# A change to a kernel

A Trainium2 kernel in Tile. Each change is traced through the code before it is run; then its result is given, and at the end why.

## The inputs

From the reference program:

~~~python
D_MODEL = 1024
BATCH = 1
SEQ = 512
DEPTH = 1
GRID_W = 64
CTX_LEN = 256
N_HEADS = 8
N_KV_HEADS = 2
HEAD_DIM = 128
ATTN_DIM = N_HEADS * HEAD_DIM
KV_DIM = N_KV_HEADS * HEAD_DIM
Q_BLOCK = 128
ROPE_THETA = 10000.0
ROPE_AXIS_DIM = HEAD_DIM // 2
SSM_DIM = 512
SSM_GROUP = 16
N_SSM_GROUPS = SSM_DIM // SSM_GROUP
SSM_STATE = 64
N_DIRECTIONS = 2
DT_MIN = 1e-3
DT_MAX = 1e-1
N_BRANCHES = 2
Q_END = ATTN_DIM
K_END = Q_END + KV_DIM
V_END = K_END + KV_DIM
U_END = V_END + SSM_DIM
D_IN = U_END + N_BRANCHES * D_MODEL
D_FF = 2816
CONV_W = 3
N_MOD = 6
EPS = 1e-6
kernel_name = 'hybrid_s5_gqa_convffn_dit_prefix'
~~~

The reference program's inputs, by name, type and shape:

~~~text
x: float32 [1, 512, 1024]
c: float32 [1, 1024]
ctx: float32 [1, 256, 1024]
c_ctx: float32 [1024]
w_mod: float32 [1, 1024, 6144]
b_mod: float32 [1, 6144]
norm1_w: float32 [1, 1024]
norm2_w: float32 [1, 1024]
w_in: float32 [1, 1024, 4096]
q_norm_w: float32 [1, 128]
k_norm_w: float32 [1, 128]
w_attn_br: float32 [1, 1024, 1024]
ssm_lambda_re: float32 [1, 2, 32, 64]
ssm_lambda_im: float32 [1, 2, 32, 64]
ssm_log_dt: float32 [1, 2, 32]
ssm_b_re: float32 [1, 2, 32, 64, 16]
ssm_b_im: float32 [1, 2, 32, 64, 16]
ssm_c_re: float32 [1, 2, 32, 16, 64]
ssm_c_im: float32 [1, 2, 32, 16, 64]
ssm_d: float32 [1, 512]
w_glu: float32 [1, 512, 2048]
w_out: float32 [1, 1024, 1024]
w_up: float32 [1, 1024, 5632]
conv_w: float32 [1, 3, 5632]
conv_b: float32 [1, 5632]
w_down: float32 [1, 2816, 1024]
final_norm_w: float32 [1024]
~~~

## The kernel

This version passes the check below.

~~~python
import math
from contextlib import ExitStack
import concourse.bass as bass
import concourse.tile as tile
from concourse import mybir
from concourse._compat import with_exitstack
from concourse.tile_scheduler import get_on_chip_tiles_written_by_instruction
F32 = mybir.dt.float32
F32R = mybir.dt.float32r
I32 = mybir.dt.int32
AF = mybir.ActivationFunctionType
OP = mybir.AluOpType
AX = mybir.AxisListType
D = 1024
KT = 8
L = 512
LC = 256
HEADS = 8
KVH = 2
HD = 128
REP = HEADS // KVH
NKEY = LC + L
NJ = 22
EPS = 1e-6
WR = 3
LOADS = "xxwcw"
WU_V = ()
DISC_V = 0
CADD = 0
PSA = ()
PSG = ()
GSG = ()
GAG = ()
BLK_IN = 1
BLK_OUT = 2
NGS = 8
MODJ = 3
PO2 = 2
PO3 = 0
PAB2 = 2
CBH = 0
CBV = 0
TA = (8, 8)
XN_V = (8, 8)
WAB_V = ()
WO_V = (1, 3, 5, 7)
MODS_ATT = [[0], [1], [2], [3], [], [], [], []]
MODS_MRG = [[4], [5], [], [], [], [], [], []]
NP = 7
NPT = 2
QN = 1
NGA = 8
FILL = [[("glu", 2 * i), ("glu", 2 * i + 1)] for i in range(4)] + [[]] * 4
K_ORDER = (0, 1, 2, 3, 4, 5, 6, 7)
MAGIC = 12582912.0
TWO_PI = 2.0 * math.pi
TWO_PI_LO = 6.283185005187988
PI_LO = 3.1415925025939941
C1 = 6.28125
C2 = 0.0019350051879882812
C3 = TWO_PI - C1 - C2
PV_BMOD, PV_N1, PV_N2, PV_FN = 0, 48, 56, 64
PV_QK, PV_C, PV_CW, PV_CB = 72, 74, 90, 222
PV_N = 266
CS_ID, CS_KA, CS_KB = 0, 128, 128 + 104
CS_E = 128 + 104 + 128
CS_N = CS_E + 32
SEC = 208
@with_exitstack
def hybrid_layer_kernel(ctx: ExitStack, tc: tile.TileContext, io, out):
    nc = tc.nc
    V, A, G, T, S = nc.vector, nc.scalar, nc.gpsimd, nc.tensor, nc.sync
    sb = ctx.enter_context(tc.tile_pool(name="sb", bufs=1))
    phase = ExitStack()
    scr = phase.enter_context(tc.tile_pool(name="ssm", bufs=1))
    def tz(shape, tag, bufs=1, dt=F32):
        return tl(shape, tag, bufs, dt, scr)
    pp = ctx.enter_context(tc.tile_pool(name="pp", bufs=1, space=bass.MemoryType.PSUM))
    def tl(shape, tag, bufs=1, dt=F32, pool=None):
        return (pool or sb).tile([128] + list(shape), dt, tag=tag, name=tag, bufs=bufs)
    def t2(n=512):
        return tl([n], "tg", 4)
    SLOTS = {"x8": 2, "h8": 4, "c8": 2, "y8": 1, "w8": 2, "g12": 2, "k12": 1}
    def k8(tag, shape, dt=F32):
        return tl(shape, tag, SLOTS[tag], dt)
    def rows(tag, dt=F32R, alloc=k8):
        t = [alloc(tag, [4, 512], dt) for _ in range(2)]
        return [t[i // 4][:, i % 4] for i in range(8)]
    def bank(name="ps", tag="a"):
        return pp.tile([128, 512], F32, tag=tag, name=name, bufs=2)
    acts = {"load": None, "run": []}
    def nosync(ins, prev):
        tc.add_manual_dep(ins, prev.name, mybir.DependencyInfo(mybir.DependencyClass.NoSync, mybir.DependencyReason.DATA),
                          reason="order")
    def table(name):
        i = A.preload_act_table_set(name).ins
        for p in acts["run"]:
            nosync(i, p)
        acts["load"], acts["run"] = i, [i]
    def act(*a, **k):
        i = A.activation(*a, **k).ins
        nosync(i, acts["load"])
        acts["run"].append(i)
    def bank2(name="ps2"):
        return pp.tile([128, 2, 512], F32, tag="s", name=name, bufs=2)
    def f(x):
        return x.bitcast(F32)
    last = [None]
    def mm(ps, l, r, start, stop):
        last[0] = T.matmul(ps, l, r, start=start, stop=stop).ins
    def mm3(ps, l, r, start, stop):
        mm(ps, l[0], r[0], start, False)
        mm(ps, l[1], r[0], False, False)
        mm(ps, l[0], r[1], False, stop)
    def split(src, hi, lo, eng=V):
        A.copy(hi, src)
        eng.tensor_tensor(lo, src, f(hi), op=OP.subtract)
    def weight(src, shape, eng=G, to=None):
        h, l = to or (tl(shape, "wh", 2, F32R), tl(shape, "wl", 2, F32R))
        n, c = (shape[0], shape[1]) if len(shape) > 1 else (1, shape[0])
        step = max(1, 512 // c)
        for i in range(0, n, step):
            m = min(step, n - i)
            pieces = (src, h, l) if len(shape) == 1 else (src[:, i:i + m], h[:, i:i + m], l[:, i:i + m])
            r = tl([m, c] if len(shape) > 1 else [c], "wr", WR)
            S.dma_start(r, pieces[0])
            split(r, pieces[1], pieces[2], eng)
        return h, l
    def ap_of(base, dims, part=None):
        return bass.AP(tensor=base.tensor, offset=base.offset, ap=[base.ap[0]] + dims)
    def in_order():
        seen, last = set(), {}
        for i in list(nc.cur_bb.bb.instructions):
            for t in get_on_chip_tiles_written_by_instruction(i):
                if t.name in seen:
                    continue
                seen.add(t.name)
                p = last.get(t.tag)
                if p is not None and p.name != i.name:
                    nosync(i, p)
                last[t.tag] = i
    pv = tl([PV_N], "pv")
    S.dma_start(pv, io["pv"])
    sp = tz([96], "sp")
    S.dma_start(sp, io["sp"])
    sd = tl([4], "sd")
    cst = tl([CS_N], "cst")
    S.dma_start(cst, io["cst"])
    ident = cst[:, CS_ID:CS_ID + 128]
    ones = tl([128], "ones")
    G.memset(ones, 1.0)
    cc = tl([8], "cc")
    for i, val in enumerate([EPS, 0.5 * math.pi, MAGIC, 1.0, 0.0, 0.0, 1.0]):
        G.memset(cc[:, i:i + 1], val)
    eps, half_pi, magic, pick = cc[:, 0:1], cc[:, 1:2], cc[:, 2:3], cc[:, 3:7]
    wms = {}
    def load_wm():
        k = len(wms)
        if k < KT:
            wms[k] = k8("w8" if k & 2 else "g12", [KT, 256])
            S.dma_start(wms[k], io["wmA"][k])
    x = [None] * 8
    cx = k8("y8", [KT, LC])
    i = 0
    for what in LOADS:
        if what == "x":
            xt = k8("x8", [4, L])
            S.dma_start(xt, io["x"][:, 4 * i:4 * i + 4])
            x[4 * i:4 * i + 4] = [xt[:, j] for j in range(4)]
            i += 1
        elif what == "c":
            S.dma_start(cx, io["ctx"])
            S.dma_start(sd, io["sd"])
        else:
            load_wm()
    table("natural_log_exp_and_others")
    cs = tl([16], "cs")
    cin = pv[:, PV_C:PV_C + 16]
    act(cs, cin, AF.Exp, scale=-1.0)
    V.tensor_scalar(cs, cs, 1.0, None, op0=OP.add)
    V.reciprocal(cs, cs)
    V.tensor_tensor(cs, cs, cin, op=OP.mult)
    def sum_squares(acc, src, i, last, ps):
        if i == 0:
            A.activation(acc, src, AF.Square)
            return
        sq = t2(acc.shape[1])
        A.activation(sq, src, AF.Square)
        if i < last:
            (V if acc.shape[1] == 512 or CADD else G).tensor_tensor(acc, acc, sq, op=OP.add)
        else:
            mm(ps, ones, acc, True, False)
            mm(ps, ones, sq, False, True)
    def rstd_of(ps, n, dst, scale, b):
        act(dst, ps, AF.Ln, scale=scale, bias=b)
        act(dst, dst, AF.Exp, scale=-0.5)
    def rstd_first(src, n):
        ps = bank("n1", "b")[:, :n]
        acc = tz([n], "ts", 2)
        for k in range(KT):
            sum_squares(acc, src(k), k, KT - 1, ps)
        rs = tz([n], "st", 2)
        rstd_of(ps, n, rs, 1.0 / D, eps)
        return rs
    rs_x = rstd_first(lambda k: x[k], L)
    rs_c = rstd_first(lambda k: cx[:, k], LC)
    sc1b = tl([8], "sc1b")
    V.tensor_scalar(sc1b, pv[:, PV_BMOD + 8:PV_BMOD + 16], 1.0, None, op0=OP.add)
    am = tl([KT, 2], "am")
    shm = tl([KT, 2], "shm")
    hh, hl = rows("h8"), rows("h8")
    ch, cl = k8("c8", [KT, LC], F32R), k8("c8", [KT, LC], F32R)
    csp = tz([KT, 32], "tp", 2)
    G.memset(csp, 0.0)
    V.tensor_copy(csp[:, :, 0:2], cs.rearrange("p (j m) -> p j m", m=2))
    turned = []
    def mod1(k):
        ps = bank("mod")
        for j in range(KT):
            c = 32 * (j % 4)
            i = T.matmul(ps[c:c + 32, 0:256], csp[:, j], wms[k][:, j], start=j < 4, stop=j >= 4, tile_position=(0, c)).ins
            if j == (MODJ if k > 1 else 0) and turned:
                nosync(i, turned.pop())
        row = tz([256], "gt", 2)
        V.tensor_copy(row, ps[:, 0:256])
        for v in range(2):
            i = T.matmul(ps[:, 256 + 2 * v:258 + 2 * v], row[:, 128 * v:128 * v + 128], cst[:, CS_E:CS_E + 2],
                         start=True, stop=True).ins
        turned.append(i)
        finish(k, ps[:, 256:258], ps[:, 258:260])
    def finish(k, sh, sc):
        V.scalar_tensor_tensor(am[:, k], sc, sc1b[:, k:k + 1],
                               pv[:, PV_N1 + k:PV_N1 + k + 1].to_broadcast([128, 2]), op0=OP.add, op1=OP.mult)
        V.tensor_scalar(shm[:, k], sh, pv[:, PV_BMOD + k:PV_BMOD + k + 1], None, op0=OP.add)
    ul = [bank2("ul") for _ in range(2)]
    uc = [bank("uc", "b") for _ in range(2)]
    for n, k in enumerate(K_ORDER):
        wh, wl = weight(io["wu"][k], [512], V if n in WU_V else G)
        load_wm()
        load_wm()
        mod1(k)
        for src, rs, size, hi, lo, m in ((x[k], rs_x, L, hh[k], hl[k], 0), (cx[:, k], rs_c, LC, ch[:, k], cl[:, k], 1)):
            (V if n < XN_V[m] else G).tensor_tensor(src, src, rs, op=OP.mult)
            A.activation(hi, src, AF.Identity, scale=am[:, k, m:m + 1], bias=shm[:, k, m:m + 1])
            if n < TA[m]:
                A.activation(src, src, AF.Identity, scale=am[:, k, m:m + 1], bias=shm[:, k, m:m + 1])
            else:
                V.tensor_scalar(src, src, am[:, k, m:m + 1], shm[:, k, m:m + 1], op0=OP.mult, op1=OP.add)
            V.tensor_tensor(lo, src, f(hi), op=OP.subtract)
        for s in range(4):
            sl = slice(128 * s, 128 * s + 128)
            w = (wh[:, sl], wl[:, sl])
            mm3(ul[s // 2][:, s % 2], w, (hh[k], hl[k]), n == 0, n == KT - 1)
            mm3(uc[s // 2][:, 256 * (s % 2):256 * (s % 2) + 256], w, (ch[:, k], cl[:, k]),
                n == 0 and s % 2 == 0, n == KT - 1 and s % 2 == 1)
    u = tl([16, 192], "k12")
    dram = ctx.enter_context(tc.tile_pool(name="dram", bufs=1, space=bass.MemoryType.DRAM))
    for s in range(4):
        us = tz([4, 192], "p", 2)
        A.copy(us[:, :, 0:64], uc[s // 2][:, 256 * (s % 2):256 * (s % 2) + 256].rearrange("p (t c) -> p t c", t=4))
        A.copy(us[:, :, 64:192], ul[s // 2][:, s % 2].rearrange("p (c t) -> p t c", t=4))
        ud = dram.tile([128, 4, 192], F32, tag="ud", name="ud", bufs=4)
        S.dma_start(ud, us)
        for t in range(4):
            S.dma_start(u[32 * t:32 * t + 32, 4 * s:4 * s + 4], ud[:, t].rearrange("(k p) c -> p k c", k=4))
    zt = tz([20, 32], "tab", 2)
    zn = []
    def sm(name):
        zn.append(name)
        return zt[:, len(zn) - 1]
    def tt(o, a, b, op, eng=V):
        eng.tensor_tensor(o, a, b, op=op)
    lr, li, ld = sp[:, 0:32], sp[:, 32:64], sp[:, 64:96]
    dtt, ldt, mag, rho, ang = sm("dt"), sm("ldt"), sm("mag"), ld, sm("ang")
    act(dtt, ld, AF.Exp)
    tt(ldt, lr, dtt, OP.mult)
    act(mag, ldt, AF.Exp)
    act(rho, ldt, AF.Exp, scale=4.0)
    tt(ang, li, dtt, OP.mult)
    def wrap(a, r, n):
        V.tensor_scalar(n, a, 1.0 / TWO_PI, MAGIC, op0=OP.mult, op1=OP.add)
        V.tensor_scalar(n, n, MAGIC, None, op0=OP.subtract)
        V.scalar_tensor_tensor(r, n, -C1, a, op0=OP.mult, op1=OP.add)
        V.scalar_tensor_tensor(r, n, -C2, r, op0=OP.mult, op1=OP.add)
        V.scalar_tensor_tensor(r, n, -C3, r, op0=OP.mult, op1=OP.add)
    z1, z2, ang4 = sm("n"), sm("n2"), sm("a4")
    r1, r4 = sm("r1"), sm("r4")
    wrap(ang, r1, z1)
    V.tensor_scalar(r1, r1, PI_LO, -PI_LO, op0=OP.min, op1=OP.max)
    V.tensor_scalar(ang4, ang, 4.0, None, op0=OP.mult)
    wrap(ang4, r4, z2)
    fr, fhi, flo = sm("fr"), sm("fhi"), sm("flo")
    V.tensor_scalar(fr, r4, 1.0 / TWO_PI, None, op0=OP.mult)
    V.tensor_scalar(fhi, fr, 192.0, None, op0=OP.add)
    V.tensor_scalar(fhi, fhi, 192.0, None, op0=OP.subtract)
    tt(flo, fr, fhi, OP.subtract)
    table("silu_and_others")
    sn, co, ab = sm("sn"), sm("co"), sm("ab")
    act(sn, r1, AF.Sin)
    A.activation(ab, r1, AF.Abs)
    act(co, ab, AF.Sin, scale=-1.0, bias=half_pi)
    hs = tz([5, 2, 32], "hs")
    ws = tz([4, 2, 32], "ws")
    tt(hs[:, 1, 0], mag, co, OP.mult)
    tt(hs[:, 1, 1], mag, sn, OP.mult)
    c1, c2 = sm("c1"), sm("c2")
    DE = V if DISC_V else G
    def cmul(o, a, b):
        tt(c1, a[:, 0], b[:, 0], OP.mult, DE)
        tt(c2, a[:, 1], b[:, 1], OP.mult, DE)
        tt(o[:, 0], c1, c2, OP.subtract, DE)
        tt(c1, a[:, 0], b[:, 1], OP.mult, DE)
        tt(c2, a[:, 1], b[:, 0], OP.mult, DE)
        tt(o[:, 1], c1, c2, OP.add, DE)
    cmul(hs[:, 2], hs[:, 1], hs[:, 1])
    cmul(hs[:, 3], hs[:, 2], hs[:, 1])
    cmul(hs[:, 4], hs[:, 2], hs[:, 2])
    den, nr = sm("den"), sm("nr")
    tt(c1, lr, lr, OP.mult, DE)
    tt(c2, li, li, OP.mult, DE)
    tt(den, c1, c2, OP.add, DE)
    V.reciprocal(den, den)
    V.tensor_scalar(nr, hs[:, 1, 0], 1.0, None, op0=OP.subtract)
    ni = hs[:, 1, 1]
    tt(c1, nr, lr, OP.mult, DE)
    tt(c2, ni, li, OP.mult, DE)
    tt(c1, c1, c2, OP.add, DE)
    tt(ws[:, 0, 0], c1, den, OP.mult, DE)
    tt(c1, ni, lr, OP.mult, DE)
    tt(c2, nr, li, OP.mult, DE)
    tt(c1, c1, c2, OP.subtract, DE)
    tt(ws[:, 0, 1], c1, den, OP.mult, DE)
    for e in range(1, 4):
        cmul(ws[:, e], ws[:, 0], hs[:, e])
    ka = cst[:, CS_KA:CS_KA + 104].rearrange("p (c a) -> p c a", c=8)
    kb = cst[:, CS_KB:CS_KB + 128].rearrange("p (c a) -> p c a", c=8)
    wa, wb = tz([32, 13], "wa"), tz([32, 16], "wb")
    for s in range(4):
        for kk, w, n in ((ka, wa, 13), (kb, wb, 16)):
            fh = fhi[:, 8 * s:8 * s + 8, None].to_broadcast([128, 8, n])
            fl = flo[:, 8 * s:8 * s + 8, None].to_broadcast([128, 8, n])
            o = w[:, 8 * s:8 * s + 8]
            ta, tq = tz([8, n], "pw1"), tz([8, n], "pw2")
            tt(ta, kk, fh, OP.mult, G)
            V.tensor_scalar(tq, ta, MAGIC, None, op0=OP.add)
            V.tensor_scalar(tq, tq, MAGIC, None, op0=OP.subtract)
            tt(ta, ta, tq, OP.subtract, G)
            tt(tq, kk, fl, OP.mult, G)
            tt(o, ta, tq, OP.add, G)
    wpads, hpads = ([k8(t, [2, 2, 4, 128]) for t in ("w8", "x8")] for _ in range(2))
    for t in wpads + hpads:
        G.memset(t, 0.0)
    y = k8("y8", [4, 512])
    blocks, tabs = {}, {}
    def padded(src, scal, cols, pad, slot):
        sre = scal[:, 0, cols]
        sim = scal[:, 1, cols]
        p1, p2 = tz([2, 8, 16], "pw1"), tz([2, 8, 16], "pw2")
        for p, sc_ in ((p1, sre), (p2, sim)):
            tt(p, src, sc_[:, None, :, None].to_broadcast([128, 2, 8, 16]), OP.mult, G)
        s0, s1 = slot
        for g in range(2):
            pa = slice(64 * g, 64 * g + 64)
            for ri in range(2):
                b0 = pad[pa, ri, 0, 0, s0 * 32 + g * 16:]
                o = ap_of(b0, [[512 + (s1 - s0) * 32, 2], [128, 4], [1, 16]])
                a_, b_ = p1[pa, ri], p2[pa, 1 - ri]
                tt(o, a_.rearrange("p (d k) q -> p d k q", d=2), b_.rearrange("p (d k) q -> p d k q", d=2),
                   OP.add if ri else OP.subtract)
    def s5_in(s):
        cols = slice(8 * s, 8 * s + 8)
        bb, cb_, cp = tz([2, 8, 16], "bb"), tz([2, 8, 16], "cb"), tz([2, 8, 32], "cp")
        S.dma_start(bb, io["sb"][s])
        S.dma_start(cb_, io["sc"][s])
        S.dma_start(cp, io["scp"][s])
        for e in range(4):
            padded(bb, ws[:, e], cols, wpads[s % 2], (3 - e, e))
        cn = tz([8, 32], "pw1")
        V.tensor_scalar(cn, cp[:, 1], -1.0, None, op0=OP.mult)
        kps = bank("kps", "b")
        for d in range(2):
            for ri, c in enumerate((cp[:, 0], cn)):
                for k in range(4):
                    T.matmul(kps[32 * k:32 * k + 32, 128 * d:128 * d + 128], c[:, d * 4 + k], wpads[s % 2][:, ri, d, k],
                             start=ri == 0, stop=ri == 1, tile_position=(0, 32 * k))
        lags = tz([8, 32], "pw2")
        for o, i, n in ((0, 0, 3), (3, 4, 4), (7, 3, 1)):
            V.transpose(lags[:, o:o + n].rearrange("p l q -> p (l q)"), kps[:, 32 * i:32 * i + 32 * n])
        V.tensor_tensor(lags[:, 3], lags[:, 3], lags[:, 7], op=OP.add)
        V.scalar_tensor_tensor(lags[:, 3], cst[:, CS_E:CS_E + 32], sd[:, s:s + 1], lags[:, 3], op0=OP.mult, op1=OP.add)
        tp = tz([4, 4, 32], "tp", 2)
        for k in range(4):
            for t in range(4):
                z = lags[32 * k:32 * k + 32, t:t + 4][:, ::-1]
                if (t + k) % 2:
                    A.copy(tp[32 * t:32 * t + 32, k], z)
                else:
                    V.tensor_copy(tp[32 * t:32 * t + 32, k], z)
        blocks[s] = cb_, tp
    def s5_out(s):
        cols = slice(8 * s, 8 * s + 8)
        for e in range(1, 5):
            padded(blocks[s][0], hs[:, e], cols, hpads[s % 2], (e - 1, 4 - e))
    def turn(pair):
        s, k = divmod(pair, 4)
        cp2 = slice(8 * s + k, 8 * s + 8, 4)
        wv, wq = tz([2, 13, 16], "wv"), tz([2, SEC], "wq")
        tt(wv, wa[:, cp2, :, None].to_broadcast([128, 2, 13, 16]),
           wb[:, cp2, None, :].to_broadcast([128, 2, 13, 16]), OP.add, G)
        wv = wv.rearrange("p c a b -> p c (a b)")
        A.activation(wq, wv, AF.Identity, bias=magic)
        V.scalar_tensor_tensor(wv, wq, MAGIC, wv, op0=OP.subtract, op1=OP.subtract)
        A.activation(wq, wv, AF.Abs)
        tab = tz([2, 420], "tab", 2)
        tv = tab[:, :, 0:2 * SEC].rearrange("p c (d n) -> p c d n", d=2)
        act(tv[:, 0], wq, AF.Sin, scale=-TWO_PI_LO, bias=half_pi)
        act(tv[:, 1], wv, AF.Sin, scale=-TWO_PI_LO)
        tabs[pair] = tv, tab.rearrange("p c (d n) -> p c d n", d=2)
    def s5_pair(pair, yps):
        s, k = divmod(pair, 4)
        tv, tout = tabs.pop(pair)
        tp = blocks[s][1]
        gps = bank("gps", "b")
        for d in range(2):
            for ri in range(2):
                i = 2 * d + ri
                T.transpose(gps[:, 128 * i:128 * i + 128], wpads[s % 2][:, ri, d, k], ident)
        gt = tz([4, 128], "gt", 2)
        A.copy(gt, gps.rearrange("p (i n) -> p i n", i=4))
        gp = bank2("gp")
        for d in range(2):
            for ri in range(2):
                i = 2 * d + ri
                mm(gp[:, d, 192 * ri:192 * ri + 192], gt[:, i], u[:, pair], True, True)
        gv = gp[:, :, 0:384].rearrange("p d (r n) -> p d r n", r=2)
        p1, p2 = tz([2, 2, 192], "p", 2), tz([2, 2, 192], "p", 2)
        cosb = tv[:, 0, :, None, 0:192].to_broadcast([128, 2, 2, 192])
        sinb = tv[:, 1, :, None, 0:192].to_broadcast([128, 2, 2, 192])
        tt(p1, gv, cosb, OP.mult)
        tt(p2, gv, sinb, OP.mult)
        tt(p1[:, :, 0], p1[:, :, 0], p2[:, :, 1], OP.add)
        tt(p1[:, :, 1], p2[:, :, 0], p1[:, :, 1], OP.subtract)
        st = tz([768], "st", 2)
        sv = [ap_of(st[:, 322 * d:], [[192, 2], [1, 254]]) for d in range(2)]
        for ri in range(2):
            c0 = 8 * s + k
            V.tensor_tensor_scan(sv[0][:, ri, 0:192], rho[:, c0:c0 + 1].to_broadcast([128, 192]), p1[:, 0, ri], 0.0,
                                 op0=OP.mult, op1=OP.add)
            c0 += 4
            V.tensor_tensor_scan(sv[1][:, ri, 253:189:-1], rho[:, c0:c0 + 1].to_broadcast([128, 64]),
                                 p1[:, 1, ri, 63::-1], 0.0, op0=OP.mult, op1=OP.add)
            V.tensor_tensor_scan(sv[1][:, ri, 189:61:-1], rho[:, c0:c0 + 1].to_broadcast([128, 128]),
                                 p1[:, 1, ri, 191:63:-1], sv[1][:, ri, 190:191], op0=OP.mult, op1=OP.add)
        q1, q2 = (tz([2, 2, 128], "ts", 2) for _ in range(2))
        sv = ap_of(st[:, 63:], [[322, 2], [192, 2], [1, 128]])
        e1, e2 = (V, V) if pair >= 14 else (G, V if pair % 2 else G)
        tt(q1, sv, tout[:, 0, :, None, 63:191].to_broadcast([128, 2, 2, 128]), OP.mult, e1)
        tt(q2, sv, tout[:, 1, :, None, 63:191].to_broadcast([128, 2, 2, 128]), OP.mult, e1)
        tt(q1[:, :, 0], q1[:, :, 0], q2[:, :, 1], OP.add, e2)
        tt(q1[:, :, 1], q1[:, :, 1], q2[:, :, 0], OP.subtract, e2)
        o = yps[:, 128 * k:128 * k + 128]
        mm(o, tp[:, k], u[:, pair, 64:192], True, False)
        for d in range(2):
            for ri in range(2):
                mm(o, hpads[s % 2][:, ri, d, k], q1[:, d, ri], False, d + ri == 2)
    def s5_end(s, yps):
        for t in range(4):
            A.copy(y[32 * s:32 * s + 32, :, t::4], yps[32 * t:32 * t + 32].rearrange("p (k c) -> p k c", k=4))
    s5_in(0)
    turn(0)
    turn(1)
    s5_out(0)
    def proj(src, i, tag="a", eng=G):
        w = weight(src[i], [KT, 128], eng)
        ps = bank("proj", tag)
        for k in range(KT):
            mm3(ps, (w[0][:, k], w[1][:, k]), (hh[k], hl[k]), k == 0, k == KT - 1)
        return ps
    rc, rsn = tl([512], "rc"), tl([512], "rsn")
    S.dma_start(rc, io["rope"][0])
    S.dma_start(rsn, io["rope"][1])
    def rope(ps, qk, o, t1, t2):
        A.mul(t2, ps, pv[:, PV_QK + qk:PV_QK + qk + 1])
        G.tensor_tensor(o, t2, rc, op=OP.mult)
        for a, b in ((slice(0, 64), slice(64, 128)), (slice(64, 128), slice(0, 64))):
            G.tensor_tensor(t1[a], t2[b], rsn[b], op=OP.mult)
        G.tensor_tensor(o, o, t1, op=OP.add)
    kk = k8("g12", [2, KVH, NKEY], F32R)
    table("natural_log_exp_and_others")
    kh, kl = kk[:, 0], kk[:, 1]
    for g in range(KVH):
        w = weight(io["wk"][g], [KT, 128])
        for n, off in ((LC, 0), (L, LC)):
            ps = bank("kp")[:, :n]
            for k in range(KT):
                mm3(ps, (w[0][:, k], w[1][:, k]), (hh[k], hl[k]) if off else (ch[:, k], cl[:, k]), k == 0, k == KT - 1)
            ss = bank("kss")[:, :n]
            sq = t2()
            A.activation(sq[:, :n], ps, AF.Square)
            mm(ss, ones, sq[:, :n], True, True)
            kr = t2(n)
            if off:
                rope(ps, 1, kr, t2(), t2())
            else:
                A.mul(kr, ps, pv[:, PV_QK + 1:PV_QK + 2])
            rs = sq[:, :n]
            rstd_of(ss, n, rs, 1.0 / HD, eps)
            G.tensor_tensor(kr, kr, rs, op=OP.mult)
            split(kr, kh[:, g, off:off + n], kl[:, g, off:off + n])
    table("silu_and_others")
    for s in range(4):
        yps = bank("yps", "b")
        for k in range(4):
            if s < 3 and k == BLK_IN:
                s5_in(s + 1)
            if s < 3 and k == BLK_OUT:
                s5_out(s + 1)
            s5_pair(4 * s + k, yps)
            if 4 * s + k + 2 < 16:
                turn(4 * s + k + 2)
        s5_end(s, yps)
    wv_ = [weight(io["wv"][i], [4, 256]) for i in range(2)]
    vv = k8("g12", [2, 6, 256], F32R)
    vh, vl = vv[:, 0], vv[:, 1]
    for j in range(6):
        ps = bank("vp")[:, :256]
        for k in range(KT):
            if j < 2:
                st_ = (ch[:, k, 128 * j:128 * j + 128], cl[:, k, 128 * j:128 * j + 128])
            else:
                st_ = (hh[k][:, 128 * j - 256:128 * j - 128], hl[k][:, 128 * j - 256:128 * j - 128])
            w = wv_[k // 4]
            mm3(ps, st_, (w[0][:, k % 4], w[1][:, k % 4]), k == 0, k == KT - 1)
        split(ps, vh[:, j], vl[:, j])
    ga, ms = rows("c8", F32), rows("x8", F32)
    def gate(kind, i, eng):
        act((ga if kind == "wga" else ms)[i], proj(io[kind], i, "a", eng), AF.Tanh, scale=0.5)
    for i in range(NGA):
        gate("wga", i, G if i in GAG else V)
    for i in range(NGS):
        gate("wgs", i, G if i in GSG else V)
    phase.close()
    phase = ExitStack()
    scr = phase.enter_context(tc.tile_pool(name="attn", bufs=1))
    mods = tl([2, 4, KT], "mods")
    def more_mods(i, after=None):
        v, half = divmod(i, 2)
        c = slice(4 * half, 4 * half + 4)
        for t in range(4):
            for s in range(2):
                wm = tz([512], "wmb", 2)
                d = S.dma_start(wm, io["wmB"][v, half, t, s]).ins
                if after is not None:
                    nosync(d, after)
                V.scalar_tensor_tensor(wm, wm, 1.0, cbs[s], op0=OP.mult, op1=OP.mult,
                                       accum_out=mods[:, s, v, 4 * half + t:4 * half + t + 1])
        V.tensor_tensor(mods[:, 0, v, c], mods[:, 0, v, c], mods[:, 1, v, c], op=OP.add)
        o = PV_BMOD + 16 + 8 * v + 4 * half
        V.tensor_tensor(mods[:, 0, v, c], mods[:, 0, v, c], pv[:, o:o + 4], op=OP.add)
    yh, yl = k8("w8", [4, 512], F32R), k8("w8", [4, 512], F32R)
    table("gelu_apprx_tanh_and_others")
    act(y, y, AF.Gelu_apprx_tanh)
    split(y, yh, yl)
    def glu(i):
        w = weight(io["wglu"][i], [4, 256])
        pa, pb = bank("ga"), bank("gb", "b")
        for p, o in ((pa, 0), (pb, 128)):
            for k in range(4):
                mm3(p, (w[0][:, k, o:o + 128], w[1][:, k, o:o + 128]), (yh[:, k], yl[:, k]), k == 0, k == 3)
        tb = t2()
        act(tb, pb, AF.Tanh, scale=0.5)
        V.scalar_tensor_tensor(tb, tb, 1.0, pa, op0=OP.add, op1=OP.mult)
        V.scalar_tensor_tensor(ms[i], ms[i], 1.0, tb, op0=OP.add, op1=OP.mult)
    table("exp_and_others")
    def newton_rsqrt(ss, y):
        xv, t = tz([4], "nx", 2), tz([4], "nt", 2)
        V.tensor_scalar(xv, ss, EPS * HD, None, op0=OP.add)
        V.tensor_scalar(y.bitcast(I32), xv.bitcast(I32), -0.5, float(0x5f3759df), op0=OP.mult, op1=OP.add)
        for _ in range(3):
            V.tensor_tensor(t, y, y, op=OP.mult)
            V.scalar_tensor_tensor(t, t, -0.5, xv, op0=OP.mult, op1=OP.mult)
            V.scalar_tensor_tensor(y, t, 1.5, y, op0=OP.add, op1=OP.mult)
    def query(h):
        ps = proj(io["wq"], h, "b")
        sq = t2()
        A.activation(sq, ps, AF.Square)
        qr = t2()
        rope(ps, 0, qr, t2(), t2())
        qh, ql = tz([512], "qh", 2, F32R), tz([512], "ql", 2, F32R)
        split(qr, qh, ql)
        return qh, ql, sq
    def query_norm(qh, ql, sq):
        ssp = bank("qss")
        by = sq.rearrange("p (b c r) -> p c b r", b=4, c=4)
        for c in range(4):
            T.matmul(ssp[32 * c:32 * c + 32, 0:128], ones[:, 0:32], by[:, c], start=True, stop=True,
                     tile_position=(0, 32 * c))
        st = tz([128], "nst")
        V.transpose(st, ssp[:, 0:128])
        rq = tz([4], "rq", 2)
        newton_rsqrt(st[:, 0:128:32], rq)
        return qh, ql, rq
    ah, al = [], []
    nxt = [query_norm(*query(0)), query_norm(*query(1))]
    for h in range(HEADS):
        g = h // REP
        if h % 4 == 0:
            for o, t in zip((ah, al), ("k12", "y8") if h < 4 else ("w8", "w8")):
                t = k8(t, [4, 512], F32R)
                o += [t[:, i] for i in range(4)]
        qh, ql, rq = nxt[h]
        P = [tz([NKEY], "P", NP) for _ in range(4)]
        sm_, nb = tz([4], "sum", 2), tz([4], "nb", 2)
        for b in range(4):
            sc_ = bank2("sc")
            qs = (qh[:, 128 * b:128 * b + 128], ql[:, 128 * b:128 * b + 128])
            mm3(sc_[:, 0], qs, (kh[:, g, 0:512], kl[:, g, 0:512]), True, True)
            mm3(sc_[:, 1, 0:256], qs, (kh[:, g, 512:768], kl[:, g, 512:768]), True, True)
            sv = sc_.rearrange("p a b -> p (a b)")[:, 0:NKEY]
            V.tensor_reduce(nb[:, b:b + 1], sv, axis=AX.X, op=OP.max)
            V.scalar_tensor_tensor(nb[:, b:b + 1], nb[:, b:b + 1], -1.0, rq[:, b:b + 1], op0=OP.mult, op1=OP.mult)
            act(P[b], sv, AF.Exp, scale=rq[:, b:b + 1], bias=nb[:, b:b + 1], accum_out=sm_[:, b:b + 1])
            V.reciprocal(sm_[:, b:b + 1], sm_[:, b:b + 1])
            if b in PSA:
                A.mul(P[b], P[b], sm_[:, b:b + 1])
            elif b in PSG:
                G.tensor_tensor(P[b], P[b], sm_[:, b:b + 1].to_broadcast([128, NKEY]), op=OP.mult)
            else:
                V.tensor_scalar(P[b], P[b], sm_[:, b:b + 1], None, op0=OP.mult)
        for kind, i in FILL[h]:
            glu(i) if kind == "glu" else gate(kind, i, G)
        if h + 2 < HEADS:
            nxt.append(query(h + 2))
        po = bank("po", "b")
        for j in range(6):
            tps = bank("tps")
            for b in range(4):
                T.transpose(tps[:, 128 * b:128 * b + 128], P[b][:, 128 * j:128 * j + 128], ident)
            pth, ptl = tz([512], "pth", NPT, F32R), tz([512], "ptl", NPT, F32R)
            split(tps, pth, ptl)
            vs = slice(128 * g, 128 * g + 128)
            mm3(po, (vh[:, j, vs], vl[:, j, vs]), (pth, ptl), j == 0, j == 5)
            if j == QN and h + 2 < HEADS:
                nxt[h + 2] = query_norm(*nxt[h + 2])
        split(po, ah[h], al[h])
        if h == CBH:
            cb = tz([2, 512], "cb")
            (V if CBV else G).tensor_tensor(cb.rearrange("p h (k c) -> p (h k) c", k=4), ident[:, None, :].to_broadcast([128, KT, 128]),
                            cs[:, 0:16:2, None].to_broadcast([128, KT, 128]), op=OP.mult)
            ps = bank2("cb")
            for s in range(2):
                mm(ps[:, s], ones, cb[:, s], True, True)
            A.copy(cb, ps)
            cbs = [cb[:, 0], cb[:, 1]]
        for i in MODS_ATT[h]:
            more_mods(i, last[0])
    g1, sh2, sc2, g2 = (mods[:, 0, v] for v in range(4))
    mh, ml = rows("h8"), rows("h8")
    for i in range(8):
        tg = t2()
        w = weight(io["wab"][i], [KT, 128], V if i in WAB_V else G)
        if i < PAB2:
            if i % 2 == 0:
                pab2 = bank2("pab2")
            ps = pab2[:, i % 2]
        else:
            ps = bank("pab")
        for k in range(KT):
            mm3(ps, (w[0][:, k], w[1][:, k]), (ah[k], al[k]), k == 0, k == KT - 1)
        V.scalar_tensor_tensor(tg, ga[i], 1.0, ps, op0=OP.add, op1=OP.mult)
        V.scalar_tensor_tensor(tg, tg, 2.0, ms[i], op0=OP.mult, op1=OP.add)
        split(tg, mh[i], ml[i])
        for j in MODS_MRG[i]:
            more_mods(j, last[0])
    g1q, a2 = tl([KT], "g1q"), tl([KT], "a2")
    V.tensor_scalar(g1q, g1, 0.25, None, op0=OP.mult)
    V.scalar_tensor_tensor(a2, sc2, 1.0, pv[:, PV_N2:PV_N2 + 8], op0=OP.add, op1=OP.mult)
    cbs = [tl([512], t) for t in ("rc", "rsn")]
    for s in range(2):
        A.copy(cbs[s], cb[:, s])
    phase.close()
    scr = ctx.enter_context(tc.tile_pool(name="tail", bufs=1))
    x1, xts = [], []
    for i in range(2):
        xt = k8("x8", [4, L])
        xts.append(xt)
        S.dma_start(xt, io["x"][:, 4 * i:4 * i + 4])
        x1 += [xt[:, j] for j in range(4)]
    room = []
    for tag, n in (("g12", 3), ("g12", 3), ("w8", 2), ("w8", 2), ("k12", 3), ("y8", 2), ("c8", 2)):
        t = k8(tag, [n, KT, 128], F32R)
        room += [t[:, i] for i in range(n)]
    wos = []
    for i in range(8):
        wos.append(weight(io["wo"][i], [KT, 128], V if i in WO_V else G, (room[2 * i], room[2 * i + 1])))
    halves = [slice(0, 256), slice(256, 512)]
    sps = bank("n2", "b")
    accs = tz([512], "accs")
    rs2 = t2()
    t8 = lambda tag, shape, dt: tz(shape, tag, 4, dt)
    fh, fl = rows("t8", alloc=t8), rows("t8", alloc=t8)
    table("natural_log_exp_and_others")
    po2 = [None]
    def out_proj(i, c):
        if (c.start == 0 and i < PO2) or (c.start > 0 and i < PO3):
            if i % 2 == 0:
                po2[0] = bank2("po2")
            ps = po2[0][:, i % 2, :256]
        else:
            ps = bank("po2")[:, :256]
        for k in range(KT):
            mm3(ps, (wos[i][0][:, k], wos[i][1][:, k]), (mh[k][:, c], ml[k][:, c]), k == 0, k == KT - 1)
        V.scalar_tensor_tensor(x1[i][:, c], ps, g1q[:, i:i + 1], x1[i][:, c], op0=OP.mult, op1=OP.add)
        sum_squares(accs[:, c], x1[i][:, c], i, 7, sps[:, c])
    def norm2(c):
        rstd_of(sps[:, c], 256, rs2[:, c], 1.0 / D, eps)
        for k in range(KT):
            t = t2(256)
            V.scalar_tensor_tensor(t, x1[k][:, c], a2[:, k:k + 1], rs2[:, c], op0=OP.mult, op1=OP.mult)
            acts["run"].append(A.activation(fh[k][:, c], t, AF.Identity, bias=sh2[:, k:k + 1]).ins)
            V.scalar_tensor_tensor(fl[k][:, c], t, sh2[:, k:k + 1], f(fh[k][:, c]), op0=OP.add, op1=OP.subtract)
    for c in halves:
        for i in range(8):
            out_proj(i, c)
        norm2(c)
    table("silu_and_others")
    acth, actl = [], []
    for tag, n in (("w8", 4), ("c8", 4), ("h8", 4), ("h8", 4), ("g12", 6)):
        for o in (acth, actl):
            t = k8(tag, [n, 512], F32R)
            o += [t[:, i] for i in range(n)]
    for j in range(NJ):
        zs = []
        ws2 = [weight(io["wup"][j, half], [KT, 128]) for half in range(2)]
        if j < 2:
            both = bank2("up2")
            for c in halves:
                for half, w in enumerate(ws2):
                    for k in range(KT):
                        mm3(both[:, half, c], (w[0][:, k], w[1][:, k]), (fh[k][:, c], fl[k][:, c]), k == 0, k == KT - 1)
        for half, w in enumerate(ws2):
            if j < 2:
                ps = both[:, half]
            else:
                ps = bank("up")
                for k in range(KT):
                    mm3(ps, (w[0][:, k], w[1][:, k]), (fh[k], fl[k]), k == 0, k == KT - 1)
            i = half * NJ + j
            cw = [pv[:, PV_CW + 44 * t + i:PV_CW + 44 * t + i + 1] for t in range(3)]
            z = tz([512], "zc", 4)
            A.activation(z, ps, AF.Identity, scale=cw[1], bias=pv[:, PV_CB + i:PV_CB + i + 1])
            V.scalar_tensor_tensor(z[:, 1:512], ps[:, 0:511], cw[0], z[:, 1:512], op0=OP.mult, op1=OP.add)
            V.scalar_tensor_tensor(z[:, 0:511], ps[:, 1:512], cw[2], z[:, 0:511], op0=OP.mult, op1=OP.add)
            zs.append(z)
        sg = t2()
        act(sg, zs[1], AF.Silu)
        G.tensor_tensor(sg, sg, zs[0], op=OP.mult)
        split(sg, acth[j], actl[j])
        if j in (4, 10):
            more_mods(6 if j == 4 else 7)
    fps = bank("fn", "b")
    accs = tz([512], "accs")
    table("natural_log_exp_and_others")
    rsf = t2()
    for i in range(8):
        ws2 = []
        for q in range(3):
            n = (8, 8, 6)[q]
            if i == 7 and q != 1:
                both = [t8("t8", [16, 128], F32R) for _ in range(2)]
            to = None if i < 7 else [b[:, 8 * (q % 2):8 * (q % 2) + n] for b in both]
            w = weight(io["wdn"][i][:, 8 * q:8 * q + n], [n, 128], G, to)
            ws2 += [(w[0][:, k], w[1][:, k]) for k in range(n)]
            if i < 7:
                if q == 0:
                    ps = bank("down")
                for j in range(8 * q, 8 * q + n):
                    mm3(ps, ws2[j], (acth[j], actl[j]), j == 0, j == NJ - 1)
        for c in [slice(0, 512)] if i < 7 else halves:
            if i == 7:
                ps = bank("down")
                for j in range(NJ):
                    mm3(ps[:, c], ws2[j], (acth[j][:, c], actl[j][:, c]), j == 0, j == NJ - 1)
            V.scalar_tensor_tensor(x1[i][:, c], ps[:, c], g2[:, i:i + 1], x1[i][:, c], op0=OP.mult, op1=OP.add)
            sum_squares(accs[:, c], x1[i][:, c], i, 7, fps[:, c])
            A.mul(x1[i][:, c], x1[i][:, c], pv[:, PV_FN + i:PV_FN + i + 1])
            if i == 7:
                rstd_of(fps[:, c], 256, rsf[:, c], 1.0 / D, eps)
                for q in range(8):
                    (G if q % 3 == 1 else V).tensor_tensor(x1[q][:, c], x1[q][:, c], rsf[:, c], op=OP.mult)
                    if q % 2:
                        S.dma_start(out[:, q - 1:q + 1, c], xts[q // 4][:, q % 4 - 1:q % 4 + 1, c])
    in_order()
def _layout(i):
    import numpy as np
    def cols(a):
        return a.reshape(-1, 128).T
    a = {k: np.asarray(v) for k, v in i.items()}
    dt = a["x"].dtype
    io = {}
    io["x"] = a["x"][0].T.reshape(8, 128, L).transpose(1, 0, 2)
    io["ctx"] = a["ctx"][0].reshape(64, 4, D).transpose(2, 1, 0).reshape(8, 128, LC).transpose(1, 0, 2)
    perm = np.concatenate([np.arange(0, HD, 2), np.arange(1, HD, 2)])
    qn, kn = a["q_norm_w"][0], a["k_norm_w"][0]
    cond = np.stack([cols(a["c"][0]), cols(a["c_ctx"])], 2).reshape(128, 16)
    io["pv"] = np.concatenate([
        cols(a["b_mod"][0]), cols(a["norm1_w"][0]), cols(a["norm2_w"][0]), cols(a["final_norm_w"]),
        np.stack([qn[perm], kn[perm]], 1), cond,
        np.concatenate([cols(a["conv_w"][0, t]) for t in range(3)], 1), cols(a["conv_b"][0])], 1)
    def pairs(v):
        v = v.reshape(2, 4, 4, 2, 64, *v.shape[3:])
        r = tuple(range(5, v.ndim))
        return v.transpose(3, 4, 1, 0, 2, *r).reshape(128, 32, *v.shape[5:])
    full = lambda v: np.broadcast_to(v[:, :, None], (2, 32, 64))
    io["sp"] = np.concatenate([pairs(a["ssm_lambda_re"][0]), pairs(a["ssm_lambda_im"][0]),
                               pairs(full(a["ssm_log_dt"][0]))], 1)
    bl = lambda re, im: np.stack([re, im], 1).reshape(128, 2, 4, 8, -1).transpose(2, 0, 1, 3, 4)
    io["sb"] = bl(pairs(a["ssm_b_re"][0]), pairs(a["ssm_b_im"][0]))
    cre, cim = (pairs(a[n][0].transpose(0, 1, 3, 2)) for n in ("ssm_c_re", "ssm_c_im"))
    io["sc"] = bl(cre, cim)
    def pad(v):
        o = np.zeros((128, 32, 2, 16), dt)
        o[:64, :, 0], o[64:, :, 1] = v[:64], v[64:]
        return o.reshape(128, 32, 32)
    io["scp"] = bl(pad(cre), pad(cim))
    io["sd"] = a["ssm_d"][0].reshape(4, 4, 32).transpose(1, 2, 0).reshape(128, 4)
    fwd_a, bwd_a = list(range(13)), [3, 2, 1, 0, 11, 10, 9, 8, 7, 6, 5, 4, 3]
    ka = np.array([fwd_a] * 4 + [bwd_a] * 4, dt) * 16
    kb = np.array([list(range(16))] * 4 + [list(range(15, -1, -1))] * 4, dt)
    io["cst"] = np.concatenate([np.eye(128, dtype=dt), np.broadcast_to(ka.reshape(1, -1), (128, 104)),
                                np.broadcast_to(kb.reshape(1, -1), (128, 128)),
                                np.tile(np.eye(32, dtype=dt), (4, 1))], 1)
    rows, colp = np.divmod(np.arange(L), 64)
    inv = (np.float32(10000.0) ** (-np.arange(0, 64, 2, dtype=np.float32) / np.float32(64))).astype(np.float32)
    an = np.concatenate([rows.astype(np.float32)[None] * inv[:, None], colp.astype(np.float32)[None] * inv[:, None]], 0)
    c_, s_ = np.cos(an), np.sin(an)
    io["rope"] = np.stack([np.concatenate([c_, c_], 0), np.concatenate([s_, -s_], 0)]).astype(dt)
    wm = a["w_mod"][0].reshape(8, 128, 6, 8, 128)
    io["wmA"] = wm[:, :, 0:2].transpose(3, 1, 0, 2, 4).reshape(8, 128, 8, 256)
    io["wmB"] = wm[:, :, 2:].reshape(2, 512, 4, 2, 4, 128).transpose(2, 3, 4, 0, 5, 1)
    w = a["w_in"][0]
    q, k, v, u, gs = w[:, :1024], w[:, 1024:1280], w[:, 1280:1536], w[:, 1536:2048], w[:, 2048:]
    def tiles(m, n=128):
        return m.reshape(m.shape[0] // 128, 128, m.shape[1] // n, n).transpose(2, 1, 0, 3)
    io["wq"] = tiles(q.reshape(D, HEADS, HD)[:, :, perm].reshape(D, -1))
    io["wk"] = tiles(k.reshape(D, KVH, HD)[:, :, perm].reshape(D, -1))
    io["wv"] = v.reshape(2, 4, 128, 256).transpose(0, 2, 1, 3)
    io["wu"] = u.reshape(8, 128, 512)
    io["wga"], io["wgs"] = tiles(gs[:, :D]), tiles(gs[:, D:])
    io["wab"], io["wo"] = tiles(a["w_attn_br"][0]), tiles(a["w_out"][0])
    wg = a["w_glu"][0].reshape(4, 4, 32, 2, 8, 128)
    io["wglu"] = wg.transpose(4, 0, 2, 1, 3, 5).reshape(8, 128, 4, 256)
    io["wup"] = tiles(a["w_up"][0]).reshape(2, NJ, 128, 8, 128).transpose(1, 0, 2, 3, 4)
    io["wdn"] = tiles(a["w_down"][0])
    return {k: np.ascontiguousarray(v) for k, v in io.items()}
def kernel(**inputs):
    import numpy as np
    import concourse.bacc as _bacc
    from concourse.bass_utils import run_bass_kernel_spmd as _run
    arrays = _layout(inputs)
    nc = _bacc.Bacc("TRN2", target_bir_lowering=False, num_devices=1)
    io = {n: nc.dram_tensor(n, v.shape, mybir.dt.from_np(v.dtype), kind="ExternalInput").ap() for n, v in arrays.items()}
    out = nc.dram_tensor("out", (128, KT, L), F32, kind="ExternalOutput").ap()
    with tile.TileContext(nc, schedule_with_timeline_sim=True) as tc:
        hybrid_layer_kernel(tc, io, out)
    r = _run(nc, [arrays], core_ids=[0])
    got = np.asarray(r.results[0]["out"])
    return np.ascontiguousarray(got.transpose(1, 0, 2).reshape(D, L).T)[None]
~~~

## The check

Each version is built for the chip and then run in the instruction-level simulator with its race detector on. The run must end, and the outputs must be finite and agree with the reference within bounds. A version can fail by a data race, a semaphore race, a deadlock, NaN or inf, wrong values, a read of memory that it has not written, or a refusal by the build. The simulator fills memory that was never written with NaN and refuses most reads of bytes that still belong to an earlier tile. Tile gives a tile its slot at its first write; tiles of one tag take their slots in the order in which the code first writes them, while other ready work may be reordered; a deadlock over slots is found when the kernel is built.

## Change 1, to the kernel above

~~~diff
--- before.py
+++ after.py
@@ -33,7 +33,7 @@
 GAG = ()
 BLK_IN = 1
 BLK_OUT = 2
-NGS = 8
+NGS = 4
 MODJ = 3
 PO2 = 2
 PO3 = 0
@@ -50,7 +50,7 @@
 NPT = 2
 QN = 1
 NGA = 8
-FILL = [[("glu", 2 * i), ("glu", 2 * i + 1)] for i in range(4)] + [[]] * 4
+FILL = [[("glu",2*i),("glu",2*i+1)] for i in range(4)]+[[("wgs",4+i)] for i in range(4)]
 K_ORDER = (0, 1, 2, 3, 4, 5, 6, 7)
 MAGIC = 12582912.0
 TWO_PI = 2.0 * math.pi
~~~

### Trace

1. Hunk one: `NGS = 8` becomes `NGS = 4`, so the loop `for i in range(NGS): gate("wgs", i, ...)` before `phase.close()` runs for i = 0..3 only. It touches `ms` (tag x8), weights (wh, wl, wr) and PSUM tag a. Hunk two: `FILL` keeps glu pairs for heads 0..3, and heads 4..7 go from empty lists to `("wgs", 4)`, `("wgs", 5)`, `("wgs", 6)`, `("wgs", 7)`. It touches the same buffers, inside the attention loop.

2. Layout of `ms`. `ga, ms = rows("c8", F32), rows("x8", F32)` makes two [4, 512] tiles for `ms`. Indices 0..3 are rows of the first tile and 4..7 rows of the second. The tag x8 has two slots (`SLOTS`), 4*512*4 = 8192 bytes per partition each.

3. Table check for the moved gates. `gate` issues `act(..., AF.Tanh, scale=0.5)`. At heads 4..7 the loaded set is `exp_and_others`. The Trainium skill's ScalarE page lists tanh in that set, and `glu` already uses Tanh under the same load. The table question closes: each `act` takes an edge from `acts["load"]`.

4. Does the moved `proj` still find its operands? It reads `hh` and `hl` (tag h8) at heads 4..7. Their next claimants are `mh, ml = rows("h8")`, first written by `split(tg, mh[i], ml[i])` after the head loop, so the last reader, head 7's gate, precedes that write in code. The weight goes through wh and wl (2 slots), wr (3 slots) and `bank("proj", "a")`, all consumed within the call. `split(..., G)` on weights works from SBUF only, so GpSimd meets no PSUM operand. No cycle arises from this.

5. Who reads `ms` between the first loop and the moved writes? `glu(i)` contains `V.scalar_tensor_tensor(ms[i], ms[i], 1.0, tb, op0=OP.add, op1=OP.mult)`, which reads `ms[i]` and writes it back. By hand:
 - Head 0: glu 0 and 1, with `ms[0]`, `ms[1]` written by gates 0 and 1.
 - Head 1: glu 2 and 3, likewise covered.
 - Head 2: glu 4 and 5, reading `ms[4]`, `ms[5]`. In the new code the gates for 4 and 5 run at heads 4 and 5.
 - Head 3: glu 6 and 7, reading `ms[6]`, `ms[7]`, whose gates run at heads 6 and 7.
 - Heads 4..7: gates 4..7 then write `ms[4..7]`.

6. Could another instruction fill the second `ms` tile before head 2? Writers of `ms` are `gate` and `glu` alone. The gate loop stops at i = 3, inside the first tile. So the first instruction that writes the second tile is the `glu(4)` one itself, and it takes its input from the same row. Dependencies follow code order, so the later gate 4 is ordered behind it as an overwrite; reordering of ready work cannot bring the gate forward.

7. What bytes does that read find? Tag x8 was used by the `x` tiles, then by the two `hpads` tiles (`k8(t, [2, 2, 4, 128])` for x8, also 8192 bytes), zeroed by `G.memset(t, 0.0)` and filled by `padded`. The second `ms` tile takes one of these slots at its first write, the `glu(4)` instruction. The bytes it reads still belong to a `hpads` tile, since nothing has written them under `ms`. The simulator refuses such a read.

8. Were the read let through, what would follow? `ms[4]` would hold a value from stale bytes, then gate 4 at head 4 would replace it with `tanh` alone. The merge line `V.scalar_tensor_tensor(tg, tg, 2.0, ms[i], ...)` would add a gate without its GLU product for i = 4..7, giving finite wrong values. This comes after the refused read.

9. Weighing. Tables, weight slots, `hh` lifetime and PSUM banks hold. The read of `ms[4]` at head 2 precedes its producer on every schedule, because code order fixes it; the wrong merge is second. The forecast is a failure by a read of bytes that still hold another tile's data.

Verdict before the run: it reads memory that it has not written, or goes out of bounds (chance of passing: 2 in 100).

### Result

The version read memory that it had not written, or went out of bounds.

~~~text
RuntimeError: Attempt to read data for sbuf tensor x8_2357 (id: 382) accessed memory that's potentially conflicting with
  - x8_794 (line 80, id: 113)
~~~

## Trying a fix

Steps 5 and 7 hold: x8_2357 is likely the second `ms` tile and x8_794 the older `hpads` tile. A repair can put gates 4..7 in the head loop before their `glu` calls, and all of those before head 4's `split(po, ...)` claims `w8` from `yh`, `yl`.

~~~diff
--- before.py
+++ after.py
@@ -51,5 +51,5 @@
 QN = 1
 NGA = 8
-FILL = [[("glu",2*i),("glu",2*i+1)] for i in range(4)]+[[("wgs",4+i)] for i in range(4)]
+FILL = [[("wgs", 4 + i), ("glu", i), ("glu", 4 + i)] for i in range(4)] + [[]] * 4
 K_ORDER = (0, 1, 2, 3, 4, 5, 6, 7)
 MAGIC = 12582912.0
~~~

Each `ms[4 + i]` is now written by its gate before its `glu` reads it, and `ms[i]` comes from the first gate loop. All eight `glu` calls still end by head 3, before `ah` and `al` reuse `w8`. The gate uses `exp_and_others` for Tanh and consumes its weights and tag a bank at once. The remaining risk is a slot order made by the extra `proj` in heads 0 to 3; it looks small, since `glu` already uses those tags there. Chance of passing: 93 in 100.

The patched version passed the check.

The run confirms that gates 4..7 can sit in the head loop ahead of their `glu` calls; the patched version was not run on a chip. The patch cures the fault but leaves heads 4..7 without filler. By the code, gates and `glu` calls could also stand in `FILL[4]`. "Steps 5 and 7 hold" is too wide, and "the older `hpads` tile" too narrow: x8 held `wpads[1]` and `hpads[1]`.

## Why change 1 failed

The deciding rule is in the check's text: most reads of bytes that still belong to an earlier tile are refused, and this one is. An in-place update does not make its tile valid, since it reads the row before it writes it. Before the change, `NGS = 8` wrote all eight rows of `ms` before `phase.close()`, ahead of every `glu`.

By the code a chip would be harmed too (not run): `glu(4)` uses stale bytes, and the later gate overwrites its result with a bare tanh.

The trace in hindsight. Step 5 decided it, with step 6.

Step 7 is false in "the two `hpads` tiles (`k8(t, [2, 2, 4, 128])` for x8". Each pass of the generator makes one w8 and one x8 tile, so x8 held `wpads[1]` and `hpads[1]`; the earlier tile need not be "a `hpads` tile". The size, 2*2*4*128*4 = 8192 bytes, is right, and the conclusion stands.

The second fault, step 8's overwrite of the GLU product, is absent from the patched version, where each head's list puts `("wgs", 4 + i)` before `("glu", 4 + i)`. The first result settles that the refused read is met first.

To carry over. When a producer is moved into a per-iteration schedule table, list for each index the iteration of the producer and of every consumer, including in-place updates that read their own output; the producer must come first in code order.
